# A change to a kernel

A Trainium2 kernel in raw Bass. Each change is traced through the code before it is run; then its result is given, and at the end why.

## The inputs

From the reference program:

~~~python
D_MODEL = 1024
BATCH = 1
SEQ = 512
DEPTH = 1
GRID_W = 64
CTX_LEN = 256
RMS_EPS = 1e-6
D_MIX = 2 * D_MODEL
HEAD_DIM = 64
SSD_WIDTH = D_MIX // 2
SSD_HEADS = SSD_WIDTH // HEAD_DIM
SSD_GROUPS = 4
SSD_HPG = SSD_HEADS // SSD_GROUPS
SSD_STATE = 128
SSD_CONV = 5
SSD_CHUNK = 128
SSD_CONV_DIM = SSD_WIDTH + 2 * SSD_GROUPS * SSD_STATE
HY_WIDTH = D_MIX - SSD_WIDTH
HY_HEADS = HY_WIDTH // HEAD_DIM
HY_ORDER = 2
HY_SHORT = 3
HY_EMB = 33
HY_BANDS = (HY_EMB - 1) // 2
HY_HIDDEN = 64
HY_TARGET = 1e-2
HY_FAST_DECAY = 0.3
HY_SLOW_DECAY = 1.5
HY_MAX_DECAY = math.log(HY_TARGET) / HY_FAST_DECAY
HY_MIN_DECAY = math.log(HY_TARGET) / HY_SLOW_DECAY
PEER_HEADS = 8
PEER_KEYS = 128
PEER_EXPERTS = PEER_KEYS * PEER_KEYS
PEER_TOPK = 16
PEER_DKEY = 256
PEER_BLOCK = 128
OFF_XBC = SSD_WIDTH
OFF_DT = OFF_XBC + SSD_CONV_DIM
OFF_HY = OFF_DT + 2 * SSD_HEADS
D_IN_PROJ = OFF_HY + (HY_ORDER + 1) * HY_WIDTH
DEPTH_2 = 2
N_EVEN = (DEPTH_2 + 1) // 2
N_ODD = DEPTH_2 // 2
def setup_inputs(seed=0):
    out = dict(first_inputs(seed))
    for name, value in second_inputs(seed + 1).items():
        if name != "x":
            out[name + "_2"] = value
    return out
def setup_inputs(seed=0):
    import zlib
    import numpy as np
    out = dict(_drawn_inputs(seed))
    spreads = {}
    factors = {'ssd_d': 2.803}
    for name, (base, spread) in spreads.items():
        noise = np.random.default_rng([zlib.crc32(name.encode()), seed]).standard_normal(out[name].shape)
        drawn = base * np.exp(spread * noise) if base else spread * noise
        out[name] = jnp.asarray(drawn.astype(out[name].dtype))
    for name, factor in factors.items():
        out[name] = (out[name] * factor).astype(out[name].dtype)
    return out
~~~

## The kernel

This version passes the check below. Parts that the changes do not touch are left out, as marked.

~~~python
import concourse.bass as bass
from concourse import mybir
# ... lines 3 to 8 stand in the diff
AX = mybir.AxisListType
class Queues:
    def __init__(self, nc, ctx):
        self.nc, self.ctx = nc, ctx
# ... lines 13 to 15 left out
        self.pend = {e: {} for e in self.q}
        for e in ("tensor", "vector", "scalar", "gpsimd"):
            self.sem(e)
    def sem(self, name):
        if name not in self.sems:
            self.sems[name] = self.ctx.enter_context(self.nc.semaphore("s_" + name))
            self.count[name] = 0
        return self.sems[name]
    def _waits(self, eng, deps):
        want = dict(self.pend[eng])
        self.pend[eng] = {}
# ... lines 27 to 35 left out
        for s, v in want.items():
            if v > self.seen[eng].get(s, 0):
                self.seen[eng][s] = v
                self.q[eng].append(("w", self.sems[s], v))
    def op(self, eng, fn, deps, inc=True):
# ... lines 41 to 45 left out
        self.q[eng].append(("o", fn, self.sems[eng], 1))
# ... lines 47 to 53 left out
    def P(self, fn, *deps, inc=True):
        return self.op("tensor", fn, deps, inc)
    def D(self, out, in_, name, *deps, eng="sync"):
        self.sem(name)
        self._waits(eng, deps)
        self.count[name] += 16
        self.q[eng].append(("o", lambda e: e.dma_start(out, in_), self.sems[name], 16))
        return (name, self.count[name])
    def barrier(self, *engines):
        for e in engines or ("tensor", "vector", "scalar", "gpsimd"):
            for s in ("tensor", "vector", "scalar", "gpsimd"):
                if self.count[s]:
                    self.pend[e][s] = self.count[s]
    def emit(self):
# ... lines 68 to 77 left out
        block.vector(lambda e: run(e, self.q["vector"]))
# ... lines 79 to 85 stand in the diff
    ("sinf", 2), ("hy_fb", 16), ("hy_norm", 8), ("norm2", 8), ("final_norm", 8), ("ln_g", 48), ("ln_b", 48),
# ... lines 87 to 93 left out
    at, out = 0, {}
# ... lines 95 to 99 left out
CST, NCST = layout(CST_COLS)
# ... lines 101 to 113 left out
class Program:
    def __init__(self, nc, T, stages, dumps=None):
        self.nc, self.T, self.stages, self.dumps = nc, T, stages, dumps
        self.ctx = ExitStack()
    def al(self, n):
        at = self.top
        self.top += n
        assert self.top <= self.size, (self.top, self.size)
# ... lines 122 to 127 stand in the diff
        at, m = CST[name]
        return self.v(self.cst0 + at + k, m if n is None else n)
    def bank(self):
        b = self.nb
        self.nb = (self.nb + 1) % 8
        assert not self.busy[b], "bank in use"
        self.busy[b] = True
        return b
# ... lines 136 to 164 stand in the diff
        if op1 is None:
# ... lines 166 to 169 left out
    def cp(self, out, a, *deps, eng="vector"):
        return self.Q.op(eng, lambda e: e.tensor_copy(out, a), deps)
    def act(self, out, a, f, *deps, bias=0.0, scale=1.0):
        return self.Q.A(lambda e: e.activation(out, a, f, bias=bias, scale=scale), *deps)
# ... lines 174 to 179 left out
    def dump(self, name, ap, *deps):
        if self.dumps is not None:
            self.Q.barrier("gpsimd")
            o = self.nc.dram_tensor("dump_" + name, tuple(ap.shape), F32, kind="ExternalOutput").ap()
            t = self.Q.D(o, ap, "dump", deps, eng="gpsimd")
            for e in ("vector", "scalar", "tensor", "sync"):
                self.Q.pend[e]["dump"] = t[1]
            self.outtok = t
            self.dumps.append("dump_" + name)
    def begin(self):
# ... lines 190 to 213 stand in the diff
        t = self.ts(out, self.PS[b][:, 0:n], scale, ALU.mult, eps, ALU.add, deps)
# ... lines 215 to 217 left out
    def sumsq(self, srcs, n, sq, lhs, deps):
        b = self.bank()
        used = [None, None]
        for k, s in enumerate(srcs):
            q = self.v(sq + 512 * (k % 2), n)
# ... lines 223 to 229 stand in the diff
            b = self.bank()
            for k in range(nt):
                t = self.mm(self.PS[b][:, 0:n], ones, srcs[k], k == 0, k == nt - 1, deps[k], self.free[b])
            nd = [self.stt(dsts[k], self.PS[b][:, 0:n], -1.0 / (128 * nt), srcs[k], ALU.mult, ALU.add, t) for k in range(nt)]
            self.done(b, nd[-1])
            srcs, deps = dsts, nd
        b, t = self.sumsq(srcs, n, wk, ones, deps)
        r = self.v(wk + 1024, n)
        t = self.rstd(b, n, 1.0 / (128 * nt), eps, r, t)
        out = []
        for k in range(nt):
# ... lines 241 to 246 stand in the diff
        t = self.act(e, x, ACT.Abs, deps)
# ... lines 248 to 259 left out
    def modulation(self):
        sc = self.al(16)
# ... lines 262 to 271 stand in the diff
        self.done(b, t)
        for i, (a, nm) in enumerate(((8, "norm1"), (56, "norm1"), (32, "norm2"))):
            self.stt(self.v(self.COL + 8 * i, 8), self.v(self.MOD + a, 8), 1.0, self.prm(nm, 0, 8), ALU.add, ALU.mult, t)
        self.Q.barrier()
    def col(self, i, k):
        return self.v(self.COL + 8 * i + k, 1)
    def mod(self, m, k):
# ... lines 279 to 290 stand in the diff
        WDT = self.al(256)
        XNC = WKB
        xc = CHB
# ... lines 294 to 310 stand in the diff
# ... lines 311 to 317 left out
        ta = self.act(self.v(S1, 32), self.prm("a_log", 0, 32), ACT.Exp, t)
        ta = self.ts(self.v(S1, 32), self.v(S1, 32), -1.0, ALU.mult, None, None, ta)
# ... lines 320 to 339 left out
        for o in range(16):
            ctx_too = o < 12
# ... lines 342 to 348 stand in the diff
            self.done(bs[0], t)
# ... lines 350 to 372 left out
        self.Q.barrier()
# ... lines 374 to 382 left out
        for d, order in ((0, (4, 5, 0, 1, 2)), (1, (5, 4, 3, 2, 1))):
# ... lines 384 to 413 left out
        self.Q.barrier("gpsimd", "vector")
# ... lines 415 to 420 left out
        self.Q.barrier()
# ... lines 422 to 425 left out
        for o in range(8):
# ... lines 427 to 470 left out
            ty = self.stt(y, y, self.prm("ssd_d", o), PS[by][:, :], ALU.mult, ALU.add, ty)
# ... lines 472 to 484 stand in the diff
                y = self.v(CHX + 512 * o, 512)
# ... lines 486 to 491 left out
            for o in (2 * g, 2 * g + 1):
                y = self.v(CHX + 512 * o, 512)
                t1 = self.stt(y, y, self.prm("ssd_norm", o), r, ALU.mult, ALU.mult, t)
# ... lines 495 to 502 stand in the diff
# ... lines 503 to 512 left out
    def shortconv(self, o, dst, wk, wst, deps=()):
        i = self.sc
        self.sc = (self.sc + 1) % 2
        b = self.bank()
        tok = self.group([self.PS[b][:, :]], [self.xn], 8, self.free[b])
        p = wk + 514 * i
        t = self.act(self.v(p + 1, 512), self.PS[b][:, :], ACT.Copy, tok, wst[i])
        self.done(b, t)
        t = self.ts(dst, self.v(p, 512), self.prm("hy_sw", o), ALU.mult, self.prm("hy_sb", o), ALU.add, t, deps)
        for j in (1, 2):
            t = self.stt(dst, self.v(p + j, 512), self.prm("hy_sw", 24 * j + o), dst, ALU.mult, ALU.add, t)
        wst[i] = t
        return t
    def sine(self, x, k, f, *deps):
# ... lines 527 to 529 left out
        for part in (6.28125, 0.0019350051879882812, 3.0199159819567e-07):
# ... lines 531 to 551 stand in the diff
        h = self.A[0:64, H2:H2 + 512]
# ... lines 553 to 555 left out
        for i, (w, r) in enumerate(((self.A[0:33, W12:W12 + 64], self.A[0:33, ZP:ZP + 512]),
# ... lines 557 to 560 left out
# ... lines 561 to 575 stand in the diff
            for half in range(2):
                self.Q.barrier("scalar")
# ... lines 578 to 599 left out
                for f in range(4):
# ... lines 601 to 621 left out
# ... lines 622 to 628 stand in the diff
                            tm = self.mm(PS[b][:, :], self.v(YF + 2048 * j + 512 * f + 128 * cc, 128),
                                         self.v(TB + 4096 + 2048 * j + 512 * f, 512), f == 0 and j == 0, f == 3 and j == 1, t4, self.free[b])
# ... lines 631 to 640 stand in the diff
                t = self.cp(hp.rearrange("p (r w) -> p r w", r=8), h.rearrange("p (w r) -> p r w", r=8), wkw)
                th = self.cp(h, hp, t, wh)
                wkw = [wkw, th]
                self.Q.barrier("tensor")
# ... lines 645 to 647 left out
        SQ, R = HF, HF + 1024
        self.Q.barrier()
        self.Q.barrier("sync")
        wr = [None, None]
        for o in range(8):
            vv = self.v(VC + 512 * o, 512)
            r = self.v(R + 512 * (o % 2), 512)
            b, t = self.sumsq([vv], 512, SQ, self.cst("bd64"), tv[o])
            t = self.rstd(b, 512, 1.0 / 64, 1e-6, r, t, wr[o % 2])
# ... lines 657 to 665 stand in the diff
        self.dump("h1", self.v(self.HX, 4096))
        self.top = self.base
    def totok4(self, SRC, DST, o, t):
        b = self.bank()
        for c in range(4):
            t1 = self.tr(self.PS[b][:, 128 * c:128 * c + 128], self.v(SRC + 512 * o + 128 * c, 128), t, self.free[b])
        d3 = self.v(DST, 4096).rearrange("p (c x) -> p c x", c=4)
        self.ut = self.cp(d3[:, :, 128 * o:128 * o + 128], self.PS[b][:, :].rearrange("p (c x) -> p c x", c=4), t1)
        self.done(b, self.ut)
# ... lines 675 to 691 stand in the diff
            tok = self.group([PS[b][:, :]], [hn], 8, nt, self.free[b])
# ... lines 693 to 695 left out
        Q.barrier("vector")
# ... lines 697 to 701 left out
        for tt in range(4):
# ... lines 703 to 758 left out
        Q.barrier()
        Q.barrier("sync")
        self.dump("et", self.v(ET, 1536))
        self.top = mark
# ... lines 763 to 765 left out
        wab, wst, tgw = [None] * 16, [None, None], []
        for t0 in range(0, 512, 4):
# ... lines 768 to 780 left out
            if t0 % 64 == 60:
# ... lines 782 to 815 stand in the diff
                    else:
                        t = self.tt(o, o, PS[b][:, :], ALU.add, tok, to[m])
                    if p == 0 and m == 0:
                        to = [None] * 8
                    to[m] = t
                    self.done(b, t)
                wv[p % 2] = tok
# ... lines 823 to 837 stand in the diff
            b = self.bank()
            tok = self.group([self.PS[b][:, :]], [src], K, deps, self.free[b])
            t = self.stt(self.H(o), self.PS[b][:, :], factor / self.ALPHA, self.H(o), ALU.mult, ALU.add, tok)
# ... lines 841 to 870 stand in the diff
        t = self.ts(dst, self.v(p, 512), self.prm(w, o), ALU.mult, self.prm(bias, o), ALU.add, t, deps)
        for j in (1, 2, 3):
            t = self.stt(dst, self.v(p + j, 512), self.prm(w, nw * j + o), dst, ALU.mult, ALU.add, t)
        wst[i] = t
# ... lines 875 to 880 stand in the diff
        tw = Q.D(self.v(RGW, 1024), T["rgw"], "rgw", eng="sync")
        tw2 = Q.D(self.v(WIF, 64), T["w_if"], "rgw", eng="sync")
        mark = self.top
        U, R, I_, GX = self.al(2048), self.al(2048), self.al(2048), self.al(2048)
        self.sc = 0
        z = [self.ms(self.v(PW + 515 * i, 3), 0.0) for i in range(2)]
        wst = [z, z]
# ... lines 888 to 891 left out
        tu = [self.conv4(self.v(U + 512 * o, 512), PW, wst, "rg_cw", 4, o, "rg_cb") for o in range(4)]
# ... lines 893 to 899 stand in the diff
        for g, dst, bias in ((0, R, "rg_ba"), (1, I_, "rg_bx")):
# ... lines 901 to 922 left out
        Q.barrier()
        self.top = mark
        QK, VT, SO, G4, GBC, EM = self.al(4096), self.al(2048), self.al(2048), self.al(4096), self.al(1024), self.al(1024)
        DW = self.al(2048)
        BC = SM + 16
# ... lines 928 to 957 left out
# ... lines 958 to 964 stand in the diff
            for c in range(4):
                t1 = self.tr(PS[b][:, 128 * c:128 * c + 128], self.v(VC + 512 * o + 128 * c, 128), t, self.free[b])
            tv = self.cp(self.v(VT, 2048).rearrange("p (c x) -> p c x", c=4)[:, :, 128 * o:128 * o + 128],
                         PS[b][:, :].rearrange("p (c x) -> p c x", c=4), t1)
# ... lines 969 to 975 stand in the diff
        wgb, wem, wdw, n = [None, None], [None, None], [tv] * 4, 0
        ty = []
        for h in range(4):
# ... lines 979 to 988 left out
            for j in range(4):
                N = 512 - 128 * j
# ... lines 991 to 1015 left out
            ty.append(t)
# ... lines 1017 to 1024 stand in the diff
        wr = [after, after]
# ... lines 1026 to 1039 left out
    def shifted(self, o, dst, wk, wst, mu):
# ... lines 1041 to 1047 stand in the diff
        t = self.tt(dst, self.v(p, 512), self.v(p + 1, 512), ALU.subtract, t)
        t = self.stt(dst, dst, mu, self.v(p + 1, 512), ALU.mult, ALU.add, t)
        wst[i] = t
        return t
    def tok4(self, src, dst, nt, o, deps, eng="vector"):
# ... lines 1053 to 1060 left out
    def odd(self):
        Q, PS, T = self.Q, self.PS, self.T
        YM = self.al(4096)
        WK, PW, PC = self.al(1536), self.al(1026), self.al(32)
# ... lines 1065 to 1067 left out
        R, K, KK = self.al(2048), self.al(2048), self.al(2048)
        AR, AT, BT, KT, VT = self.al(4096), self.al(2048), self.al(2048), self.al(2048), self.al(2048)
        mark = self.top
        V, LW, AV, CU = self.al(2048), self.al(2048), self.al(2048), self.al(2048)
        E1 = YM
# ... lines 1073 to 1078 stand in the diff
            t3.append(self.shifted(o, self.v(d, 512), PW, wst, self.prm("rk_mu", o)))
# ... lines 1080 to 1097 left out
        wr = [None, None]
# ... lines 1099 to 1133 left out
        for c in range(4):
# ... lines 1135 to 1141 left out
                         PS[b][:, :].rearrange("p (c x) -> p c x", c=4), ACT.Copy, t)
# ... lines 1143 to 1149 stand in the diff
            buf = bufs[sl]
            MQ, NQ, XT, X, Z, L, AU = (buf + a for a in (0, 1024, 2048, 2560, 3072, 3584, 4096))
# ... lines 1152 to 1248 left out
        Q.barrier()
# ... lines 1250 to 1263 left out
        ty = []
# ... lines 1265 to 1281 left out
            self.done(b, t1)
# ... lines 1283 to 1288 stand in the diff
        tw = Q.D(self.A[0:16, GB:GB + 256], T["gla_gB"], "gla", eng="scalar")
# ... lines 1290 to 1292 left out
        for at, n, f in proj:
# ... lines 1294 to 1300 stand in the diff
# ... lines 1301 to 1364 left out
        ty = []
# ... lines 1366 to 1379 left out
# ... lines 1380 to 1387 stand in the diff
    p = Program(nc, T, stages, dumps)
    with p.ctx:
# ... lines 1390 to 1394 left out
        if "inj" in T:
# ... lines 1396 to 1414 stand in the diff
        p.Q._waits("sync", [t])
        p.Q.emit()
def blocks(w):
    K, N = w.shape
    a = w.reshape(K // 128, 128, N // 128, 128).transpose(2, 0, 1, 3)
    return units(a.reshape(-1, 128, 128))
# ... lines 1421 to 1444 left out
        parts = [c, s, c.T / 512, s.T / 512]
        dft.append(np.concatenate([x.reshape(4, 128, 512).transpose(1, 0, 2).reshape(128, 2048) for x in parts], 1))
# ... lines 1447 to 1454 left out
def lay_out(I):
    I = {k: np.asarray(v) for k, v in I.items()}
# ... lines 1457 to 1459 left out
    P = {
        "c": cols(I["c"]), "cctx": cols(I["c_ctx"]), "b_mod": cols(I["b_mod"]), "norm1": cols(I["norm1"]),
        "ssd_cw": cols(I["ssd_conv_w"]), "ssd_cb": cols(I["ssd_conv_b"]), "a_log": row(I["ssd_a_log"]),
        "dt_bias": row(I["ssd_dt_bias"]), "ssd_d": cols(np.repeat(I["ssd_d"].reshape(-1), 64)),
        "ssd_norm": cols(I["ssd_norm"]), "hy_sw": cols(I["hy_short_w"]), "hy_sb": cols(I["hy_short_b"]),
        "hy_b1": pad(I["hy_b1"]), "hy_b2": pad(I["hy_b2"]),
# ... lines 1466 to 1476 left out
    prm = np.concatenate([P[n] for n, _ in PRM_COLS], 1)
# ... lines 1478 to 1480 left out
# ... lines 1481 to 1487 stand in the diff
# ... lines 1488 to 1519 left out
    T = {n: nc.dram_tensor(f"in_{n}", a.shape, F32, kind="ExternalInput").ap() for n, a in arrays.items()}
# ... lines 1521 to 1524 left out
~~~

## The check

Each version is built for the chip and then run in the instruction-level simulator with its race detector on. The run must end, and the outputs must be finite and agree with the reference within bounds. A version can fail by a data race, a semaphore race, a deadlock, NaN or inf, wrong values, a read of memory that it has not written, or a refusal by the build. The simulator fills memory that was never written with NaN and refuses most reads of bytes that still belong to an earlier tile.

## Change 1, to the kernel above

~~~diff
--- before.py
+++ after.py
@@ -3,6 +3,7 @@
 from contextlib import ExitStack
 import numpy as np
 F32 = mybir.dt.float32
+F32R = mybir.dt.float32r
 U32 = mybir.dt.uint32
 ALU = mybir.AluOpType
 ACT = mybir.ActivationFunctionType
@@ -79,7 +80,8 @@
         block.scalar(lambda e: run(e, self.q["scalar"]))
         block.gpsimd(lambda e: run(e, self.q["gpsimd"]))
         block.sync(lambda e: run(e, self.q["sync"]))
-RING = 6
+RS, RW = 3, 3
+RAW = ("w_mod",)
 PRM_COLS = [
     ("c", 8), ("cctx", 8), ("b_mod", 48), ("norm1", 8), ("ssd_cw", 80), ("ssd_cb", 16), ("a_log", 32),
     ("dt_bias", 32), ("ssd_d", 8), ("ssd_norm", 8), ("hy_sw", 72), ("hy_sb", 24), ("hy_b1", 1), ("hy_b2", 1),
@@ -122,6 +124,14 @@
         return at
     def v(self, at, n):
         return self.A[:, at:at + n]
+    def window(self, at, n):
+        if (at, n) not in self.windows:
+            self.windows[at, n] = self.nc.alloc_sbuf_tensor_at(f"R{at}_{n}", [128, n], F32R, offset=self.at0 + 4 * at)
+        self.live = [w for w in self.live if w[0] + w[1] <= at or w[0] >= at + n] + [(at, n)]
+        return self.windows[at, n][:, :]
+    def vr(self, at, n):
+        a, m = next(w for w in self.live if w[0] <= at and at + n <= w[0] + w[1])
+        return self.windows[a, m][:, at - a:at - a + n]
     def prm(self, name, k=0, n=1):
         return self.v(self.prm0 + PRM[name][0] + k, n)
     def cst(self, name, k=0, n=None):
@@ -136,29 +146,53 @@
     def done(self, b, *toks):
         self.busy[b] = False
         self.free[b] = list(toks)
-    def blk(self):
-        u, j = divmod(self.cur, 8)
-        self.cur += 1
-        return self.v(self.ring0 + 1024 * (u % RING) + 128 * j, 128), self.loaded[u], u, j == 7
-    def load_unit(self, u, *deps):
+    def load_unit(self, u):
         if u < len(self.units):
             name, i = self.units[u]
-            s = u % RING
-            self.loaded[u] = self.Q.D(self.v(self.ring0 + 1024 * s, 1024), self.T[name][i], f"ring{s}", *deps)
+            s = u % RS
+            self.loaded[u] = self.Q.D(self.v(self.st0 + 1024 * s, 1024), self.T[name][i], f"st{s}", self.st_free.get(u - RS))
+    def split_units(self, upto):
+        while self.next_split <= upto and self.next_split in self.loaded:
+            u = self.next_split
+            self.next_split += 1
+            if self.units[u][0] in RAW:
+                continue
+            st, wr = self.st0 + 1024 * (u % RS), self.wr0 + 2048 * (u % RW)
+            t = self.split(self.v(st, 1024), wr, wr + 1024, 1024, self.loaded[u], self.wr_free.get(u - RW))
+            self.splitted[u] = t
+            self.st_free[u] = t
+            self.load_unit(u + RS)
+    def split(self, src, hi, lo, n, *deps, hi_eng="scalar", lo_eng="vector"):
+        h, l = self.window(hi, n), self.window(lo, n)
+        hv = h.bitcast(F32)
+        t = self.act(h, src, ACT.Copy, deps) if hi_eng == "scalar" else self.cp(h, src, deps, eng=hi_eng)
+        return self.tt(l, src, hv, ALU.subtract, t, eng=lo_eng)
+    def released(self, u, tok):
+        self.wr_free[u] = tok
+        if self.units[u][0] in RAW:
+            self.st_free[u] = tok
+            self.load_unit(u + RS)
+        self.split_units(u + RW)
     def mm(self, out, lhsT, rhs, start, stop, *deps, inc=None):
         return self.Q.P(lambda e: e.matmul(out, lhsT, rhs, start=start, stop=stop), *deps,
                         inc=stop if inc is None else inc)
     def group(self, outs, rhss, K, *deps):
         tok = None
         for k in range(K):
-            w, loaded, u, last = self.blk()
+            u, j = divmod(self.cur, 8)
+            self.cur += 1
+            at = self.wr0 + 2048 * (u % RW) + 128 * j
+            hi, lo = self.vr(at, 128), self.vr(at + 1024, 128)
             for i, (o, r) in enumerate(zip(outs, rhss)):
-                fin = i == len(outs) - 1
-                tok = self.mm(o, w, r(k), k == 0, k == K - 1, loaded, deps,
-                              inc=fin and (k == K - 1 or last))
-            if last:
-                self.load_unit(u + RING, tok)
+                xh, xl = r(k)
+                self.mm(o, hi, xh, k == 0, False, self.splitted[u], deps, inc=False)
+                self.mm(o, hi, xl, False, False, inc=False)
+                tok = self.mm(o, lo, xh, False, k == K - 1, inc=i == len(outs) - 1 and (k == K - 1 or j == 7))
+            if j == 7:
+                self.released(u, tok)
         return tok
+    def pair(self, at, nt, w=512):
+        return lambda k: (self.vr(at + w * k, w), self.vr(at + w * (nt + k), w))
     def tt(self, out, a, b, op, *deps, eng="vector"):
         return self.Q.op(eng, lambda e: e.tensor_tensor(out, a, b, op), deps)
     def ts(self, out, a, s1, op0, s2=None, op1=None, *deps, eng="vector"):
@@ -190,24 +224,31 @@
         nc, ctx = self.nc, self.ctx
         self.Q = Queues(nc, ctx)
         self.size = 53100
-        self.A = ctx.enter_context(nc.sbuf_tensor("A", [128, self.size], F32))
+        self.at0 = (nc.sbuf_base + 63) // 64 * 64
+        self.A = nc.alloc_sbuf_tensor_at("A", [128, self.size], F32, offset=self.at0)
+        self.windows, self.live = {}, []
         self.PS = [ctx.enter_context(nc.psum_tensor(f"ps{i}", [128, 512], F32)) for i in range(8)]
         self.top, self.nb, self.busy, self.free = 0, 0, [False] * 8, [[] for _ in range(8)]
-        self.ring0 = self.al(1024 * RING)
+        self.st0 = self.al(1024 * RS)
+        self.wr0 = self.al(2048 * RW)
         self.prm0 = self.al(NPRM)
         self.cst0 = self.al(NCST)
         self.units = [(n, i + j) for n, i, m in stream_order(self.stages) for j in range(m)]
-        self.loaded, self.cur = {}, 0
+        self.loaded, self.cur, self.next_split = {}, 0, 0
+        self.st_free, self.wr_free, self.splitted = {}, {}, {}
         self.tp = self.Q.D(self.v(self.prm0, NPRM), self.T["prm"], "prm", eng="scalar")
         self.tc = self.Q.D(self.v(self.cst0, NCST), self.T["cst"], "cst", eng="scalar")
-        for u in range(RING):
+        for u in range(RS):
             self.load_unit(u)
+        self.split_units(RW - 1)
         for e in ("vector", "scalar", "tensor", "gpsimd"):
             self.Q.pend[e].update({"prm": 16, "cst": 16})
         self.MOD = self.al(96)
         self.COL = self.al(64)
         self.HX = self.al(4096)
         self.base = self.top
+        self.HR = self.base
+        self.HODD = self.base + 17954
     def H(self, k):
         return self.v(self.HX + 512 * k, 512)
     def rstd(self, b, n, scale, eps, out, *deps):
@@ -223,7 +264,7 @@
             t = self.act(q, s, ACT.Square, used[k % 2], deps[k] if isinstance(deps, list) and len(deps) == len(srcs) else deps)
             used[k % 2] = self.mm(self.PS[b][:, 0:n], lhs, q, k == 0, k == len(srcs) - 1, t, self.free[b], inc=True)
         return b, used[(len(srcs) - 1) % 2]
-    def norm(self, srcs, dsts, n, gains, shifts, eps, wk, deps, mean=False):
+    def norm(self, srcs, dsts, n, gains, shifts, eps, wk, deps, mean=False, parts=None):
         ones = self.cst("ones")
         nt = len(srcs)
         if mean:
@@ -241,6 +282,9 @@
             u = self.stt(dsts[k], srcs[k], gains[k], r, ALU.mult, ALU.mult, t)
             if shifts is not None:
                 u = self.act(dsts[k], dsts[k], ACT.Identity, u, bias=shifts[k])
+            if parts is not None:
+                u = [u, self.split(dsts[k], parts + n * k, parts + n * (nt + k), n, u,
+                                   lo_eng="gpsimd" if k % 2 else "vector")]
             out.append(u)
         return out
     def softplus(self, x, e, w, p, *deps):
@@ -262,10 +306,24 @@
         pc = self.prm("c", 0, 16).rearrange("p (a k) -> p k a", a=2)
         s = self.v(sc, 16).rearrange("p (k a) -> p k a", a=2)
         t = self.act(s, pc, ACT.Silu)
+        ROW = self.al(6144)
+        tr = []
+        for n in range(12):
+            b = self.bank()
+            for k in range(8):
+                u, j = divmod(self.cur, 8)
+                self.cur += 4
+                w = self.v(self.st0 + 1024 * (u % RS) + 128 * j, 512)
+                tok = self.mm(self.PS[b][0:2, :], self.v(sc + 2 * k, 2), w, k == 0, k == 7, self.loaded[u], t, self.free[b], inc=True)
+                if j == 4:
+                    self.released(u, tok)
+            tr.append(self.cp(self.A[0:2, ROW + 512 * n:ROW + 512 * n + 512], self.PS[b][0:2, :], tok))
+            self.done(b, tr[-1])
         b = self.bank()
         ps = self.PS[b]
         for o in range(48):
-            tok = self.group([ps[:, 2 * o:2 * o + 2]], [lambda k: self.v(sc + 2 * k, 2)], 8, t, self.free[b])
+            tok = self.Q.P(lambda e, o=o: e.transpose(ps[:, 2 * o:2 * o + 2], self.A[0:2, ROW + 128 * o:ROW + 128 * o + 128],
+                                                      self.A[0:2, self.cst0:self.cst0 + 2]), tr, self.free[b])
         m3 = self.v(self.MOD, 96).rearrange("p (a o) -> p o a", a=2)
         t = self.tt(m3, ps[:, 0:96].rearrange("p (o a) -> p o a", a=2),
                     self.prm("b_mod", 0, 48).unsqueeze(2).to_broadcast([128, 48, 2]), ALU.add, tok)
@@ -279,12 +337,14 @@
         return self.v(self.MOD + 8 * m + k, 1)
     def first(self):
         Q, PS, T = self.Q, self.PS, self.T
+        top = self.top
         self.modulation()
-        XN = self.al(4096)
+        self.top = top
         CHX = self.al(4096)
         mark = self.top
         CHB, CHC = self.al(3072), self.al(2048)
         XTOK, BTOK, XDF, HS = self.al(6144), self.al(3072), self.al(4096), self.al(8192)
+        XN = HS
         WKB = self.al(2048)
         WK = self.HX
         DT, AA, AC, DTE, ET, DW, S1, S2, S3 = (self.al(192) for _ in range(9))
@@ -294,17 +354,23 @@
         tx = Q.D(self.v(self.HX, 4096).rearrange("p (k t) -> p k t", k=8), T["xT"].rearrange("(k p) t -> p k t", p=128), "x", eng="scalar")
         tcx = Q.D(self.v(xc, 2048).rearrange("p (k t) -> p k t", k=8), T["ctxT"].rearrange("(k p) t -> p k t", p=128), "x2", eng="scalar")
         tw = Q.D(self.v(WDT, 256), T["w_dt"], "wdt", eng="scalar")
-        nt = self.norm([self.H(k) for k in range(8)], [self.v(XN + 512 * k, 512) for k in range(8)], 512,
-                       [self.col(0, k) for k in range(8)], [self.mod(0, k) for k in range(8)], 1e-6, XTOK, [tx] * 8)
-        ntc = self.norm([self.v(xc + 256 * k, 256) for k in range(8)], [self.v(XNC + 256 * k, 256) for k in range(8)], 256,
+        nt = self.norm([self.H(k) for k in range(8)], [self.v(CHX + 512 * k, 512) for k in range(8)], 512,
+                       [self.col(0, k) for k in range(8)], [self.mod(0, k) for k in range(8)], 1e-6, XTOK, [tx] * 8, parts=XN)
+        ntc = self.norm([self.v(xc + 256 * k, 256) for k in range(8)], [self.v(BTOK + 256 * k, 256) for k in range(8)], 256,
                         [self.col(1, k) for k in range(8)], [self.v(self.MOD + 48 + k, 1) for k in range(8)], 1e-6, XTOK + 1536, [tcx] * 8)
+        for k in range(8):
+            self.split(self.v(BTOK + 256 * k, 256), WKB + 256 * k, XDF + 2048 + 256 * k, 256, ntc[k])
         self.Q.barrier()
-        self.dump("xn", self.v(XN, 4096))
-        def xn(k):
-            return self.v(XN + 512 * k, 512)
-        self.xn = xn
+        self.dump("xn", self.v(CHX, 4096))
+        xnd = self.nc.dram_tensor("normed", (128, 4096), F32, kind="Internal").ap()
+        txs = Q.D(xnd, self.v(CHX, 4096), "xns", nt)
+        for e in ("scalar", "vector"):
+            Q.pend[e]["xns"] = 16
+        self.xn = self.pair(XN, 8)
+        def xnc(k):
+            return self.vr(WKB + 256 * k, 256), self.vr(XDF + 2048 + 256 * k, 256)
         def xnt(k, tt):
-            return self.v(XN + 512 * k + 128 * tt, 128) if tt < 4 else self.v(XNC + 256 * k + 128 * (tt - 4), 128)
+            return self.v(CHX + 512 * k + 128 * tt, 128) if tt < 4 else self.v(BTOK + 256 * k + 128 * (tt - 4), 128)
         b = self.bank()
         for tt in range(6):
             for k in range(8):
@@ -342,7 +408,7 @@
             i = o % 2
             bs = [self.bank()] + ([self.bank()] if ctx_too else [])
             outs = [PS[bs[0]][:, 0:512]] + ([PS[bs[1]][:, 0:256]] if ctx_too else [])
-            rh = [xn, lambda k: self.v(XNC + 256 * k, 256)][:len(bs)]
+            rh = [self.xn, xnc][:len(bs)]
             tok = self.group(outs, rh, 8, self.free[bs[0]], self.free[bs[-1]])
             pb, ab = PB + 776 * i, AB + 772 * i
             t = self.act(self.v(pb + 2, 512), PS[bs[0]][:, 0:512], ACT.Copy, tok, wpb[i])
@@ -472,13 +538,19 @@
             self.done(by, ty)
         self.Q.barrier()
         self.dump("y", self.v(CHX, 4096))
+        self.top = mark
+        XN = self.al(8192)
+        self.xn = self.pair(XN, 8)
+        XR = self.al(4096)
+        tx = Q.D(self.v(XR, 4096), xnd, "xnr", txs, eng="scalar")
+        tn = [self.split(self.v(XR + 512 * k, 512), XN + 512 * k, XN + 4096 + 512 * k, 512, tx) for k in range(8)]
         ZW, SQ, R = WK, WK + 1024, WK + 2048
         wz, wr = [None] * 2, [None, None]
         for g in range(4):
             ty = []
             for o in (2 * g, 2 * g + 1):
                 b = self.bank()
-                tok = self.group([PS[b][:, :]], [xn], 8, self.free[b])
+                tok = self.group([PS[b][:, :]], [self.xn], 8, tn, self.free[b])
                 zz = self.v(ZW + 512 * (o % 2), 512)
                 t = self.act(zz, PS[b][:, :], ACT.Silu, tok, wz[o % 2])
                 self.done(b, t)
@@ -495,8 +567,8 @@
             wr[g % 2] = t1
         self.Q.barrier()
         self.dump("ossd", self.v(CHX, 4096))
-        self.top = mark
-        self.hyena(CHX)
+        self.top = mark + 8192
+        self.hyena(CHX, mark)
     def to_tok(self, o, dl, dc, t, XTOK, BTOK):
         dst, w, at = (XTOK, 1024, 128 * o) if o < 8 else (BTOK, 512, 128 * (o - 8))
         b, b2 = self.bank(), self.bank()
@@ -531,21 +603,44 @@
             t = self.stt(x, k, -part, x, ALU.mult, ALU.add, t)
         t = self.ts(x, x, 3.1415925, ALU.min, -3.1415925, ALU.max, t)
         return self.act(x, x, ACT.Sin, t)
-    def hyena(self, OS):
+    def hyena(self, OS, low):
         Q, PS, T = self.Q, self.PS, self.T
         VC = self.al(4096)
         UT = self.al(4096)
-        mark = self.top
-        TB = self.al(8192)
-        HF = self.al(4096)
-        YF = self.al(4096)
-        KW = self.al(2048)
         WK = self.al(1028)
-        DEC, W3 = self.HX, self.HX + 2048
-        H2, XO, W12, ZP = self.al(512), self.al(1024), self.al(128), KW
+        XP = self.al(2048)
         self.sc = 0
         z = [self.ms(self.v(WK + 514 * i + a, 1), 0.0) for i in range(2) for a in (0, 513)]
         wst = [z, z]
+        xd = self.nc.dram_tensor("factors", (16, 128, 512), F32, kind="Internal").ap()
+        tv, tfac, wxp = [], [], [None] * 4
+        for o in range(24):
+            if o < 8:
+                tv.append(self.shortconv(o, self.v(VC + 512 * o, 512), WK, wst))
+                if o:
+                    self.totok4(VC, UT, o - 1, tv[o - 1])
+                continue
+            if o == 8:
+                self.totok4(VC, UT, 7, tv[7])
+            at = self.v(XP + 512 * (o % 4), 512)
+            t = self.shortconv(o, at, WK, wst, wxp[o % 4])
+            wxp[o % 4] = Q.D(xd[o - 8], at, f"xp{o % 4}", t, eng="gpsimd")
+            tfac.append(wxp[o % 4])
+        self.dump("vc", self.v(VC, 4096))
+        Q.barrier()
+        for e in ("scalar", "gpsimd"):
+            for i in range(4):
+                Q.pend[e][f"xp{i}"] = 64
+        keep = self.top
+        self.top = low
+        HF = self.al(4096)
+        YF = self.al(4096)
+        assert self.top <= keep
+        self.top = keep
+        TB = self.al(8192)
+        KW = self.al(2048)
+        DEC, W3 = self.HX, self.HX + 2048
+        H2, XO, W12, ZP = self.al(512), XP, self.al(128), KW
         tz = [Q.D(self.A[0:33, ZP:ZP + 512], T["zpos"], "hz", eng="scalar"),
               Q.D(self.A[0:33, W12:W12 + 64], T["hy_w1"], "hz", eng="scalar"),
               Q.D(self.A[0:64, W12 + 64:W12 + 128], T["hy_w2"], "hz", eng="scalar")]
@@ -561,15 +656,8 @@
             self.done(b, t)
             t = self.sine(h, kk, P64("sinf", i), t)
         th = t
-        tv = []
-        for o in range(8):
-            tv.append(self.shortconv(o, self.v(VC + 512 * o, 512), WK, wst))
-            if o:
-                self.totok4(VC, UT, o - 1, tv[o - 1])
-        self.totok4(VC, UT, 7, tv[7])
         wh = wy = wkw = None
-        self.dump("vc", self.v(VC, 4096))
-        wtb = []
+        wxo = [None] * 4
         for order in range(2):
             self.Q.barrier("scalar")
             tt = Q.D(self.v(TB, 8192), T["dft"][order], "dft", eng="scalar")
@@ -622,7 +710,7 @@
                     wkw = [t4, td2]
                 for cc in range(4):
                     o = 4 * half + cc
-                    tx1 = self.shortconv(8 * (order + 1) + o, self.v(XO + 512 * (cc % 2), 512), WK, wst)
+                    tx1 = Q.D(self.v(XO + 512 * cc, 512), xd[8 * order + o], f"xo{cc}", tfac, wxo[cc], eng="gpsimd")
                     b = self.bank()
                     for f in range(4):
                         for j in range(2):
@@ -631,10 +719,8 @@
                     vv = self.v(VC + 512 * o, 512)
                     t = self.stt(vv, vv, self.prm("hy_fb", 8 * order + o), PS[b][:, :], ALU.mult, ALU.add, tm)
                     self.done(b, t)
-                    t = self.tt(vv, vv, self.v(XO + 512 * (cc % 2), 512), ALU.mult, t, tx1)
-                    tv[o] = t
-                    if order == 0 and half == 1:
-                        pass
+                    t = self.tt(vv, vv, self.v(XO + 512 * cc, 512), ALU.mult, t, tx1)
+                    tv[o] = wxo[cc] = t
                 wy = tm
             if order == 0:
                 hp = self.A[0:64, KW:KW + 512]
@@ -657,9 +743,14 @@
             wr[o % 2] = self.stt(vv, vv, self.prm("hy_norm", o), r, ALU.mult, ALU.mult, t)
         tx = Q.D(self.v(self.HX, 4096).rearrange("p (k t) -> p k t", k=8), T["xT"].rearrange("(k p) t -> p k t", p=128), "x", eng="sync")
         src = [OS + 512 * k for k in range(8)] + [VC + 512 * k for k in range(8)]
+        assert TB + 8192 <= self.size
+        Q.barrier()
+        self.top = UT
+        OP = self.al(16384)
+        to = [self.split(self.v(src[k], 512), OP + 512 * k, OP + 8192 + 512 * k, 512, lo_eng="gpsimd" if k % 2 else "vector") for k in range(16)]
         for o in range(8):
             b = self.bank()
-            tok = self.group([PS[b][:, :]], [lambda k: self.v(src[k], 512)], 16, wr, self.free[b])
+            tok = self.group([PS[b][:, :]], [self.pair(OP, 16)], 16, to, self.free[b])
             t = self.stt(self.H(o), PS[b][:, :], self.mod(2, o), self.H(o), ALU.mult, ALU.add, tok, tx)
             self.done(b, t)
         self.Q.barrier()
@@ -675,17 +766,18 @@
         return self.ut
     def peer(self):
         Q, PS, T = self.Q, self.PS, self.T
-        HN = self.al(4096)
+        HN = self.HR
+        self.top = HN + 8192
+        dense = self.top
         ET = self.al(1536)
         mark = self.top
         QT, SK, SC, S2, CA, CB = self.al(8192), self.al(256), self.al(2048), self.al(2048), self.al(2048), self.al(2048)
         V16, I16, IF, SV, CI, CJ, EG, M8 = (self.al(256) for _ in range(8))
         WK = SC
         ts = Q.D(self.v(SK, 256), T["subk"], "subk", eng="scalar")
-        nt = self.norm([self.H(k) for k in range(8)], [self.v(HN + 512 * k, 512) for k in range(8)], 512,
-                       [self.col(2, k) for k in range(8)], [self.mod(3, k) for k in range(8)], 1e-6, WK, [None] * 8)
-        def hn(k):
-            return self.v(HN + 512 * k, 512)
+        nt = self.norm([self.H(k) for k in range(8)], [self.v(CA + 512 * k, 512) for k in range(8)], 512,
+                       [self.col(2, k) for k in range(8)], [self.mod(3, k) for k in range(8)], 1e-6, WK, [None] * 8, parts=HN)
+        hn = self.pair(HN, 8)
         tq = []
         for o in range(16):
             b = self.bank()
@@ -782,34 +874,42 @@
                 t = Q.D(gd[tg], self.v(STG + 8192 * (tg % 2), 8192), f"gw{tg % 2}", t)
                 wst[tg % 2] = t
                 tgw.append(t)
-        self.top = mark
-        OUT, GB, AC = self.al(4096), self.al(8192), self.al(8192)
+        self.top = dense
+        OUT, TM, GB, AC = self.al(4096), self.al(1024), self.al(6144), self.al(16384)
         Q.barrier("sync", "scalar", "vector", "tensor")
         gv = gd.rearrange("g i x -> i g x")
-        def load_g(g, *deps):
-            return Q.D(self.v(GB + 4096 * (g % 2), 4096).rearrange("p (g x) -> p g x", g=8), gv[:, :, 512 * g:512 * g + 512],
-                       f"gr{g % 2}", *deps)
-        wg = [load_g(0, tgw), load_g(1)]
-        ta, wv = {}, [None, None]
+        wg, rg = {}, {}
+        def load_g(n):
+            if n < 32:
+                wg[n] = Q.D(self.v(GB + 2048 * (n % 3), 2048).rearrange("p (g x) -> p g x", g=8), gv[:, :, 256 * n:256 * n + 256],
+                            f"gr{n % 3}", tgw, rg.get(n - 3))
+        for n in range(3):
+            load_g(n)
+        ta, wv, wtm = {}, [None, None], [None, None]
         for g in range(17):
             if g < 16:
-                gb = self.v(GB + 4096 * (g % 2), 4096).rearrange("p (g j t) -> p g j t", g=8, j=8)
                 ta[g] = []
                 for j in range(8):
+                    n, jj = 2 * g + j // 4, j % 4
+                    if jj == 2 and n:
+                        load_g(n + 2)
+                    gb = self.v(GB + 2048 * (n % 3), 2048).rearrange("p (g j t) -> p g j t", g=8, j=4)
                     b = self.bank()
                     tok = self.group([PS[b][:, :]], [hn], 8, self.free[b])
-                    ac = self.v(AC + 4096 * (g % 2) + 512 * j, 512)
-                    t = self.act(ac, PS[b][:, :], ACT.Gelu, tok, wv[g % 2], tgw if g == 0 else None)
+                    ac = self.v(TM + 512 * (j % 2), 512)
+                    t = self.act(ac, PS[b][:, :], ACT.Gelu, tok, wtm[j % 2], tgw if g == 0 else None)
                     self.done(b, t)
                     a3 = ac.rearrange("p (g t) -> p g t", g=8)
-                    ta[g].append(self.tt(a3, a3, gb[:, :, j, :], ALU.mult, t, wg[g % 2]))
-                if g + 2 < 16:
-                    wg[g % 2] = load_g(g + 2, ta[g][-1])
+                    t = rg[n] = self.tt(a3, a3, gb[:, :, jj, :], ALU.mult, t, wg[n])
+                    at = AC + 8192 * (g % 2) + 512 * j
+                    wtm[j % 2] = self.split(ac, at, at + 4096, 512, t, wv[g % 2], tgw if g == 0 else None,
+                                            lo_eng="gpsimd")
+                    ta[g].append(wtm[j % 2])
             if g:
                 p = g - 1
                 for m in range(8):
                     b = self.bank()
-                    tok = self.group([PS[b][:, :]], [lambda j: self.v(AC + 4096 * (p % 2) + 512 * j, 512)], 8, ta[p], self.free[b])
+                    tok = self.group([PS[b][:, :]], [self.pair(AC + 8192 * (p % 2), 8)], 8, ta[p], self.free[b])
                     o = self.v(OUT + 512 * m, 512)
                     if p == 0:
                         t = self.cp(o, PS[b][:, :], tok)
@@ -823,15 +923,18 @@
         self.dump("pe", self.v(OUT, 4096))
         tr = [self.stt(self.H(k), self.v(OUT + 512 * k, 512), self.mod(5, k), self.H(k), ALU.mult, ALU.add, to[k]) for k in range(8)]
         self.norm([self.H(k) for k in range(8)], [self.H(k) for k in range(8)], 512,
-                  [self.prm("final_norm", k) for k in range(8)], None, 1e-6, AC, tr)
+                  [self.prm("final_norm", k) for k in range(8)], None, 1e-6, AC, tr, parts=self.HR)
         Q.barrier()
         self.dump("x1", self.v(self.HX, 4096))
         self.top = self.base
     ALPHA = 4.0 ** 0.25
-    def ln(self, i, wk, deps):
+    def ln(self, i, wk, deps, parts):
         return self.norm([self.H(k) for k in range(8)], [self.H(k) for k in range(8)], 512,
                          [self.prm("ln_g", 8 * i + k) for k in range(8)], [self.prm("ln_b", 8 * i + k) for k in range(8)],
-                         1e-5 / self.ALPHA ** 2, wk, deps, mean=True)
+                         1e-5 / self.ALPHA ** 2, wk, deps, mean=True, parts=parts)
+    def split_tiles(self, src, at, nt, *deps):
+        return [self.split(self.v(src + 512 * k, 512), at + 512 * k, at + 512 * (nt + k), 512, deps,
+                           lo_eng="gpsimd" if k % 2 else "vector") for k in range(nt)]
     def add_back(self, src, K, factor, *deps):
         out = []
         for o in range(8):
@@ -841,30 +944,35 @@
             self.done(b, t)
             out.append(t)
         return out
-    def ffn(self, i):
+    def ffn(self, i, parts):
         PS = self.PS
-        HB = self.al(22 * 512)
+        self.top = self.HR + 8192
+        HB = self.al(22 * 1024)
         WK = self.al(1536)
+        TM = self.al(1024)
+        hr = self.pair(self.HR, 8)
         th = []
+        wtm = [None, None]
         for f in range(22):
             bg, bu = self.bank(), self.bank()
-            tg = self.group([PS[bg][:, :]], [self.H], 8, self.free[bg])
-            hb = self.v(HB + 512 * f, 512)
-            t = self.act(hb, PS[bg][:, :], ACT.Silu, tg)
+            tg = self.group([PS[bg][:, :]], [hr], 8, self.free[bg])
+            hb = self.v(TM + 512 * (f % 2), 512)
+            t = self.act(hb, PS[bg][:, :], ACT.Silu, tg, wtm[f % 2])
             self.done(bg, t)
-            tu = self.group([PS[bu][:, :]], [self.H], 8, self.free[bu])
+            tu = self.group([PS[bu][:, :]], [hr], 8, self.free[bu])
             t = self.tt(hb, hb, PS[bu][:, :], ALU.mult, t, tu)
             self.done(bu, t)
-            th.append(t)
-        t = self.add_back(lambda k: self.v(HB + 512 * k, 512), 22, 0.5, th)
-        self.ln(i, WK, t)
+            wtm[f % 2] = self.split(hb, HB + 512 * f, HB + 512 * (22 + f), 512, t, lo_eng="gpsimd")
+            th.append(wtm[f % 2])
+        t = self.add_back(self.pair(HB, 22), 22, 0.5, th)
+        self.ln(i, WK, t, parts)
         self.Q.barrier()
         self.top = self.base
     def conv4(self, dst, wk, wst, w, nw, o, bias, *deps):
         i = self.sc
         self.sc = (self.sc + 1) % 2
         b = self.bank()
-        tok = self.group([self.PS[b][:, :]], [self.H], 8, self.free[b])
+        tok = self.group([self.PS[b][:, :]], [self.pair(self.HR, 8)], 8, self.free[b])
         p = wk + 515 * i
         t = self.act(self.v(p + 3, 512), self.PS[b][:, :], ACT.Copy, tok, wst[i])
         self.done(b, t)
@@ -875,6 +983,8 @@
         return t
     def even(self):
         Q, PS, T = self.Q, self.PS, self.T
+        hr = self.pair(self.HR, 8)
+        self.top = self.HR + 8192
         YM = self.al(4096)
         WK, PW, SM = self.al(1536), self.al(1030), self.al(64)
         RGW, WIF = self.al(1024), self.al(64)
@@ -893,7 +1003,7 @@
         tg = []
         for o in range(4):
             b = self.bank()
-            tok = self.group([PS[b][:, :]], [self.H], 8, self.free[b])
+            tok = self.group([PS[b][:, :]], [hr], 8, self.free[b])
             t = self.act(self.v(GX + 512 * o, 512), PS[b][:, :], ACT.Gelu_apprx_tanh, tok)
             self.done(b, t)
         tg = t
@@ -958,7 +1068,7 @@
         VC = DW
         for o in range(4):
             b = self.bank()
-            tok = self.group([PS[b][:, :]], [self.H], 8, self.free[b])
+            tok = self.group([PS[b][:, :]], [hr], 8, self.free[b])
             t = self.act(self.v(VC + 512 * o, 512), PS[b][:, :], ACT.Copy, tok)
             self.done(b, t)
             b = self.bank()
@@ -969,7 +1079,7 @@
             self.done(b, tv)
         for o in range(4):
             b = self.bank()
-            tok = self.group([PS[b][:, :]], [self.H], 8, self.free[b])
+            tok = self.group([PS[b][:, :]], [hr], 8, self.free[b])
             tso = self.act(self.v(SO + 512 * o, 512), PS[b][:, :], ACT.Sigmoid, tok)
             self.done(b, tso)
         sc = float(128 ** -0.5)
@@ -1017,8 +1127,9 @@
         self.head_norm([YM + 2048 + 512 * h for h in range(4)], "ones", 128, 1e-6, "ml_norm", None, WK, DW, ty, after=wdw)
         t = self.tt(self.v(YM + 2048, 2048), self.v(YM + 2048, 2048), self.v(SO, 2048), ALU.mult, tso, self.hn_tok)
         self.dump("yml", self.v(YM + 2048, 2048))
-        t = self.add_back(lambda k: self.v(YM + 512 * k, 512), 8, 1.0, t)
-        self.ln(1, WK, t)
+        t = self.split_tiles(YM, QK, 8, t, ty)
+        t = self.add_back(self.pair(QK, 8), 8, 1.0, t)
+        self.ln(1, WK, t, self.HR)
         Q.barrier()
         self.top = self.base
     def head_norm(self, tiles, mat, n, eps, gain, shift, wk, r2, deps, after=None):
@@ -1041,7 +1152,7 @@
         i = self.sc
         self.sc = (self.sc + 1) % 2
         b = self.bank()
-        tok = self.group([self.PS[b][:, :]], [self.H], 8, self.free[b])
+        tok = self.group([self.PS[b][:, :]], [self.pair(self.HODD, 8)], 8, self.free[b])
         p = wk + 513 * i
         t = self.act(self.v(p + 1, 512), self.PS[b][:, :], ACT.Copy, tok, wst[i])
         self.done(b, t)
@@ -1073,6 +1184,9 @@
         self.sc = 0
         z = [self.ms(self.v(PW + 513 * i, 1), 0.0) for i in range(2)]
         wst = [z, z]
+        assert AT == self.HODD
+        hxd = self.nc.dram_tensor("waiting", (128, 4096), F32, kind="Internal").ap()
+        ths = Q.D(hxd, self.v(self.HX, 4096), "hxs")
         t3 = []
         for o in range(12):
             d = (R, K, V)[o // 4] + 512 * (o % 4)
@@ -1143,7 +1257,9 @@
             self.done(b, t)
         Q.barrier()
         self.top = mark
-        WT, HH = self.al(2048), self.al(2048)
+        WT, HH = self.HX, self.HX + 2048
+        for e in ("vector", "scalar"):
+            Q.pend[e]["hxs"] = 16
         bufs = [self.al(4608) for _ in range(2)]
         wb = [None, None]
         def head(h, sl):
@@ -1283,6 +1399,12 @@
         self.dump("yrk", self.v(YM, 2048))
         Q.barrier()
         self.top = top0
+        for e in ("sync", "scalar"):
+            Q.barrier(e)
+        HR = self.al(8192)
+        hr = self.pair(HR, 8)
+        thx = Q.D(self.v(self.HX, 4096), hxd, "hxl", ths)
+        tsp = self.split_tiles(self.HX, HR, 8, thx)
         GQ, GK, BC, VC, SO = self.al(1024), self.al(1024), self.al(1024), self.al(2048), self.al(2048)
         KE, VT, KT, AT, KV, S = self.al(1024), self.al(2048), self.al(1024), self.al(2048), self.al(2048), self.al(2048)
         E1, E2, GB, WG, GD, DC = self.al(1024), self.al(1024), self.al(256), self.al(128), self.al(512), self.al(16)
@@ -1294,7 +1416,7 @@
             tp[at] = []
             for o in range(n):
                 b = self.bank()
-                tok = self.group([PS[b][:, :]], [self.H], 8, self.free[b])
+                tok = self.group([PS[b][:, :]], [hr], 8, tsp, self.free[b])
                 t = self.act(self.v(at + 512 * o, 512), PS[b][:, :], f, tok)
                 self.done(b, t)
                 tp[at].append(t)
@@ -1380,8 +1502,9 @@
         self.head_norm([YM + 2048 + 512 * h for h in range(4)], "ones", 128, 1e-5, "gla_norm", None, WK, E1, ty)
         t = self.tt(self.v(YM + 2048, 2048), self.v(YM + 2048, 2048), self.v(SO, 2048), ALU.mult, self.hn_tok)
         self.dump("ygla", self.v(YM + 2048, 2048))
-        t = self.add_back(lambda k: self.v(YM + 512 * k, 512), 8, 1.0, t)
-        self.ln(4, WK, t)
+        t = self.split_tiles(YM, HR, 8, t, ty)
+        t = self.add_back(self.pair(HR, 8), 8, 1.0, t)
+        self.ln(4, GQ, t, self.HR)
         Q.barrier()
         self.top = self.base
 def build(nc, T, stages, dumps=None):
@@ -1396,19 +1519,21 @@
             t = p.Q.D(p.v(p.HX, 4096).rearrange("p (k t) -> p k t", k=8), T["inj"].rearrange("(k p) t -> p k t", p=128), "inj")
             for e in ("vector", "scalar", "tensor", "gpsimd"):
                 p.Q.pend[e].update({"inj": 16})
+            p.split_tiles(p.HX, p.HR, 8, t)
+            p.Q.barrier()
         if "even" in stages:
-            p.ffn(0)
+            p.ffn(0, p.HR)
             p.dump("a0", p.v(p.HX, 4096))
             p.even()
             p.dump("b0", p.v(p.HX, 4096))
-            p.ffn(2)
+            p.ffn(2, p.HR)
             p.dump("c0", p.v(p.HX, 4096))
         if "odd" in stages:
-            p.ffn(3)
+            p.ffn(3, p.HODD)
             p.dump("a1", p.v(p.HX, 4096))
             p.odd()
             p.dump("b1", p.v(p.HX, 4096))
-            p.ffn(5)
+            p.ffn(5, None)
             p.dump("c1", p.v(p.HX, 4096))
         p.Q.barrier("sync")
         t = p.Q.D(T["out"].rearrange("(k p) t -> p k t", p=128), p.v(p.HX, 4096).rearrange("p (k t) -> p k t", k=8), "out")
@@ -1481,7 +1606,7 @@
     out = {
         "prm": np.ascontiguousarray(prm), "cst": cst, "dft": dft, "zpos": zpos, "decay": decay,
         "xT": np.ascontiguousarray(I["x"][0].T), "ctxT": np.ascontiguousarray(I["ctx"][0].T),
-        "w_mod": blocks(I["w_mod"][0]),
+        "w_mod": np.ascontiguousarray(I["w_mod"][0].reshape(4, 2, 128, 12, 512).transpose(3, 0, 2, 1, 4)).reshape(48, 128, 1024),
         "w_in": blocks(np.concatenate([w_in[:, 1024:3072], w_in[:, :1024], w_in[:, 3104:]], 1)),
         "w_dt": kp(w_in[:, 3072:3104]), "w_out": blocks(I["w_out"][0]),
         "hy_w1": I["hy_w1"][0], "hy_w2": I["hy_w2"][0], "hy_w3": I["hy_w3"][0],
~~~

### Trace

1. Hunks in order.
- Header: adds `F32R`; `RING = 6` becomes `RS, RW = 3, 3` and `RAW`.
- `window`/`vr`: float32r views laid over the bytes of `A`.
- Ring: stage slots `st0` (semaphores `st{s}`), split slots `wr0`, three matmuls per block in `group`.
- `begin`: fixed address for `A`, new `HR`, `HODD`.
- `norm`: optional `parts`, lo halves partly on gpsimd.
- `modulation`: two-row products into `ROW`, then 48 transposes.
- `first`: `XN` aliases `HS`; normed values go to DRAM `normed` and return.
- `hyena`: 24 short convolutions first, 16 tiles to DRAM `factors`, `OP` for the output projection.
- `peer`: `HN` at `HR`, three-slot `GB`, `TM`, doubled `AC`.
- `ln`, `split_tiles`, `ffn`, `conv4`, `even`: operands from split pairs.
- `odd`: split input at `HODD`, HX saved to DRAM `waiting` by `hxs`, HX reused for `WT, HH`, reloaded by `hxl`.
- `build`, `lay_out`: parts arguments and the `w_mod` layout.

2. Modulation ring. Does `self.cur += 4` walk whole units? For n=0, k=0 gives unit 0, j=0, columns 0..511; k=1 gives j=4, columns 512..1023, then `released(0, tok)`. Each n consumes 4 units, and 12 of them consume 48. The new layout `transpose(3, 0, 2, 1, 4)` gives (12, 4, 128, 2, 512), so unit 4n+m holds rows 256m..256m+255 of column block n. The match is exact.

3. Handover from raw to split units. At u=45, `released` loads unit 48 after `st_free[45]`, then `split_units(48)` splits it into slot 0, with `wr_free.get(45)`, and loads unit 51 after that split. At 46 and 47 the pairs are 49/52 and 50/53. Every wait names an instruction recorded earlier, so no cycle forms. In the steady state, release of u splits u+3, which was loaded when u was split. A slot's next load waits for the lo token, which follows the hi copy and the previous load, so one `st` semaphore never has two transfers in flight.

4. Operand legality. `split` writes `h` and `l` through float32r windows and reads hi back through `bitcast(F32)`. Gpsimd lo operations take SBUF operands only. A group accumulates hi·hi, hi·lo, lo·hi with `start` on the first and `stop` on the last. The token at j=7 carries its increment. The transpose uses the first two columns of the constants as identity; the layout of those columns is left out.

5. `first`: is CHX overwritten before it is saved? `txs = Q.D(xnd, self.v(CHX, 4096), "xns", nt)` waits for the norm, and scalar and vector are given `Q.pend[e]["xns"] = 16`. The dt products read CHX on TensorE earlier in its queue than the convolution groups whose tokens release the writers. Hi/lo in HS spans 8192; the context pair fills WKB 2048 and XDF+2048..4095. After the SSD barrier, XN and XR take mark..mark+12287, and `tx` waits on `txs`. This holds on the printed lines.

6. `hyena` counts. Sixteen `xp` transfers over four semaphores give 4 × 16 = 64, matching `Q.pend[e][f"xp{i}"] = 64`. A slot's next convolution waits for its preceding store through `wxp`. The `xo` load waits for `tfac` and `wxo[cc]`. Factor index 8·order+4·half+cc agrees with o−8. HF and YF fill exactly the old XN, after a barrier. OP runs from UT for 16384 and leaves VC and CHX intact.

7. `peer`. At n=1, jj=2, `load_g(3)` waits for `rg[0]`, the last multiplication on slot 0. At n=29 it loads 31; at n=30 and 31 nothing. `ac` is reused two j later, after the gpsimd lo. AC half g%2 waits on `wv[g % 2]`. The pair's lo offset, 4096, matches `at + 4096`. The final norm writes HR after `tr`, which follows every HN read. Closed.

8. `ffn` and `even`. HB hi and lo offsets are 512f and 512(22+f), as in `pair(HB, 22)`. In `even`, `split_tiles(YM, QK, 8, t, ty)` needs 8192 where QK has 4096; the excess falls on VT and SO, whose reads precede `t` and `ty`. The `rgw` load on sync lands in HB's old bytes: the preceding ring load on sync waits for a split which itself waits for the last product of the add-back, so that overlap is ordered.

9. `odd`: the same question for `ths = Q.D(hxd, self.v(self.HX, 4096), "hxs")`. It is issued on the default engine, sync, with no dependency. HX was last written by `self.ln(i, WK, t, parts)` in `ffn(3, p.HODD)`: `norm` writes `dsts[k]` in place, first by vector and then by `ACT.Identity`. What makes sync wait for those? `ffn` ends with `self.Q.barrier()`, and `barrier` loops over `("tensor", "vector", "scalar", "gpsimd")` by default. Sync gets nothing in `pend`.

10. Can an earlier sync wait cover it? The last sync entry from `ffn(3)` comes from the final `released(u, tok)` in `add_back` at o=7: `load_unit(u + 6)` waits for the split of u+3. That split is recorded before the last residual addition `self.stt(self.H(o), ...)` and before all of `ln`. Its vector count is therefore lower than the count of any `ln` write. The scalar Identity writes come later still. Queue order on sync says nothing about other engines; the architecture page of the Trainium skill says that engines run their own streams and synchronise only through semaphores.

11. Could a printed line between help? `p.dump("a1", ...)` sets waits only when `dumps` is not None. The `self.ms` lines are not sync entries. Three lines, 1065 to 1067, are left out. `AT == self.HODD` = base+17954 needs 1024 allocated there (4096+1536+1026+32+6144+4096 = 16930), and `top0` must be set. They need hold no sync barrier; the printed text shows none. Elsewhere the kernel writes `Q.barrier("sync")` before such a transfer, as in `hyena` and before `out`.

12. Consequence. Once the split of u+3 is done and the loads queued ahead are issued, sync may launch the save of HX while the final residual, the mean subtraction, the gain and the shift are still rewriting HX. No wait orders the DMA read against those writes. The stored `waiting` copy could be un-normalised, and the reload into the GLA half would carry it, so wrong values would follow.

13. Remainder. The later reload is guarded by `Q.barrier(e)` for sync and scalar and by `ths`. WT/HH writers wait for `hxs` on vector and scalar. The final `ln(4, GQ, t, self.HR)` overlays YM only after `add_back`. None of these opens.

14. Weighing. The ring, the DRAM round trips and the aliases close on printed lines. The `hxs` save lacks any order after the `ln` of `ffn(3)`, and a race detector needs no unlucky timing to report it. Wrong values would be second. The left-out lines are the only reserve. The forecast is a data race on HX.

Verdict before the run: it fails with a data race (chance of passing: 19 in 100).

### Result

The version was refused by the build.

~~~text
AssertionError: SBUF tensor R39186_512_56 offset=173256 not aligned to 32
  line 357, in first: nt = self.norm([self.H(k) for k in range(8)], [self.v(CHX + 512 * k, 512) for k in range(8)], 512,
  line 286, in norm: u = [u, self.split(dsts[k], parts + n * k, parts + n * (nt + k), n, u,
  line 166, in split: h, l = self.window(hi, n), self.window(lo, n)
  line 129, in window: self.windows[at, n] = self.nc.alloc_sbuf_tensor_at(f"R{at}_{n}", [128, n], F32R, offset=self.at0 + 4 * at)
~~~

## Trying a fix

The message says that the float32r tensor for the window at element 39186, 512 wide, would start at byte 173256, which is not a multiple of 32. `window` places it at `self.at0 + 4 * at`; 173256 - 4 × 39186 = 16512, a multiple of 64, so `at` itself must be a multiple of 8, and 39186 leaves 2. It is XN, aliased to HS, which lies 22528 above `self.base`; the base is therefore 16658, which also leaves 2. The change set this off by laying windows over an arena packed without alignment. A repair must round the base, where HR starts. The same slip recurs behind the 1030-wide PW before QK in `even`, and behind the 1026-wide PW before HR and HODD in `odd`. Padding only these places leaves the left-out allocations alone. The unordered `hxs` save of step 9 gets its missing sync barrier.

~~~diff
--- before.py
+++ after.py
@@ -247,7 +247,8 @@
         self.COL = self.al(64)
         self.HX = self.al(4096)
+        self.top = (self.top + 7) // 8 * 8
         self.base = self.top
         self.HR = self.base
-        self.HODD = self.base + 17954
+        self.HODD = self.base + 17960
     def H(self, k):
         return self.v(self.HX + 512 * k, 512)
@@ -987,5 +988,5 @@
         self.top = self.HR + 8192
         YM = self.al(4096)
-        WK, PW, SM = self.al(1536), self.al(1030), self.al(64)
+        WK, PW, SM = self.al(1536), self.al(1032), self.al(64)
         RGW, WIF = self.al(1024), self.al(64)
         tw = Q.D(self.v(RGW, 1024), T["rgw"], "rgw", eng="sync")
@@ -1173,5 +1174,5 @@
         Q, PS, T = self.Q, self.PS, self.T
         YM = self.al(4096)
-        WK, PW, PC = self.al(1536), self.al(1026), self.al(32)
+        WK, PW, PC = self.al(1536), self.al(1032), self.al(32)
         LR, LW_ = self.al(512), self.al(512)
         tw = Q.D(self.v(LW_, 512), T["lora"], "lora", eng="sync")
@@ -1187,4 +1188,5 @@
         assert AT == self.HODD
         hxd = self.nc.dram_tensor("waiting", (128, 4096), F32, kind="Internal").ap()
+        Q.barrier("sync")
         ths = Q.D(hxd, self.v(self.HX, 4096), "hxs")
         t3 = []
~~~

The base becomes 16664, and every printed window then starts at a multiple of 8 elements: QK at base + 16008, HODD at base + 17960. The arena grows by 6 to 12 elements; the printed totals stay below 53100, the GLA half of `odd` being the tightest. The left-out allocations in `odd` must still sum to 1024. The sync barrier names only recorded work, so it adds no cycle. The build stopped early, so a later fault may still be hidden. Chance of passing: 62 in 100.

The patched version passed the check.

The run confirms that all windows the build placed are aligned and that the patched version has no further fault that the check reports, though nothing ran on a chip. The padding cures the placement and gives up only a few elements. The sync barrier was not tested alone. The ring loads queued after it already wait, through the splits, for products of `odd` that follow the `ln` of `ffn(3)`, so it adds an order only for the save. That the GLA half is "the tightest" guesses where the left-out `top0` is set.

## Why change 1 failed

The builder's rule decides the case: an SBUF tensor placed by `alloc_sbuf_tensor_at` must start at a multiple of 32 bytes. The Trainium skill's SBUF page asks only for element-size alignment, so the builder is stricter here. Before the change no tensor was placed inside `A` by offset; one float32 tensor was sliced, so the odd sizes that `self.top += n` carries along were harmless.

On a chip. The build refuses this version, so no program exists and nothing reaches a chip.

The trace in hindsight. Step 4 went wrong. It tested dtype, engine and the accumulate flags of the windows, but never where `offset=self.at0 + 4 * at` lands, and took any column as a legal start.

Printed code showed the uneven starts, though only the message states the 32-byte rule. `at0` is deliberately rounded to 64, while `HR = self.base` and `HODD = self.base + 17954` differ by 2 modulo 8, and both are window starts. Whatever `base` is, they cannot both be multiples of 32 bytes. Step 11 even summed to 16930 + 1024 with the 1026 in it, and used the total only for the `assert`.

The race of steps 9 to 12 was never run by itself, since the build stopped first and the patched version orders the save. The printed lines support it as likely: `barrier()` leaves out sync, and `ths` carries no dependency. In the patched version `Q.barrier("sync")` makes the save wait for the recorded writes of HX. The forecast ranked that race first without clearing the build.

To carry over. When a change places separate tensors by byte offset inside a hand-managed arena, reduce every start modulo the builder's 32 bytes, including table sizes and odd scratch sizes such as 1026, before looking for races.
